# A change to a kernel

A Trainium2 kernel in Tile. Each change is traced through the code before it is run; then its result is given, and at the end why.

## The inputs

From the reference program:

~~~python
D_MODEL = 1024
BATCH = 1
SEQ = 256
DEPTH = 2
DN_ALPHA = (2.0 * DEPTH) ** 0.25
DN_BETA = (8.0 * DEPTH) ** -0.25
LN_EPS = 1e-5
NEG_INF = -1e30
D_FF = 256 * ((8 * D_MODEL // 3 + 255) // 256)
MACARON_WEIGHT = 0.5
CONV_CH = D_MODEL
CONV_WIDTH = 31
SSM_D_INNER = D_MODEL
SSM_HEAD_DIM = 64
SSM_HEADS = SSM_D_INNER // SSM_HEAD_DIM
SSM_GROUPS = 4
SSM_HEADS_PER_GROUP = SSM_HEADS // SSM_GROUPS
SSM_STATE = 128
SSM_CONV_WIDTH = 4
SSM_CHUNK = 256
SSM_CONV_DIM = SSM_D_INNER + 2 * SSM_GROUPS * SSM_STATE
NSA_HEAD_DIM = 64
NSA_HEADS = D_MODEL // NSA_HEAD_DIM
NSA_KV_HEADS = 4
NSA_GQA = NSA_HEADS // NSA_KV_HEADS
CMP_LEN = 32
CMP_STRIDE = 16
CMP_HIDDEN = 2 * NSA_HEAD_DIM
SEL_BLOCK = 64
N_SELECT = 16
WINDOW = 512
Q_BLOCK = 64
FORCED_SCORE = 1e4
ROPE_THETA = 10000.0
N_BRANCH = 3
A_IN = 2 * CONV_CH
B_IN = 2 * SSM_D_INNER + 2 * SSM_GROUPS * SSM_STATE + SSM_HEADS
C_IN = NSA_HEADS * NSA_HEAD_DIM + 6 * NSA_KV_HEADS * NSA_HEAD_DIM + 3 * NSA_HEADS
def setup_inputs(seed=0):
    out = dict(first_inputs(seed))
    for name, value in second_inputs(seed + 1).items():
        if name != "x":
            out[name + "_2"] = value
    return out
def setup_inputs(seed=0):
    import zlib
    import numpy as np
    out = dict(_drawn_inputs(seed))
    spreads = {}
    factors = {'ada_b': 8.0,
     'conv_a_b': 8.0,
     'norm_a_g': 8.0,
     'norm_a_b': 8.0,
     'ssm_conv_b': 8.0,
     'ssm_a_log': 2.668,
     'ssm_d': 6.433,
     'ssm_norm_w': 8.0,
     'cmp_pe_k': 8.0,
     'cmp_pe_v': 8.0,
     'cmp_k_w1': 8.0,
     'cmp_k_w2': 8.0,
     'cmp_v_w1': 4.925,
     'cmp_v_w2': 4.173,
     'norm_mix_2': 3.054,
     'att_q_norm_2': 8.0,
     'att_k_norm_2': 8.0,
     'att_sinks_2': 61.792,
     'm_head_norm_2': 7.019}
    for name, (base, spread) in spreads.items():
        noise = np.random.default_rng([zlib.crc32(name.encode()), seed]).standard_normal(out[name].shape)
        drawn = base * np.exp(spread * noise) if base else spread * noise
        out[name] = __import__('jax').numpy.asarray(drawn.astype(out[name].dtype))
    for name, factor in factors.items():
        out[name] = (out[name] * factor).astype(out[name].dtype)
    return out
~~~

## The kernel

This version passes the check below. Parts that the changes do not touch are left out, as marked.

~~~python
import itertools
import math
from contextlib import ExitStack
import numpy as np
import concourse.bass as bass
import concourse.tile as tile
from concourse import mybir
from concourse._compat import with_exitstack
F32 = mybir.dt.float32
F32R = mybir.dt.float32r
BF16 = mybir.dt.bfloat16
AF = mybir.ActivationFunctionType
# ... lines 13 to 15 left out
P = 128
T = 256
D = 1024
KT = 8
DEPTH = 2
ALPHA = (2.0 * DEPTH) ** 0.25
# ... lines 22 to 26 left out
C_ID = 0
C_CAUS = 128
C_STRICT = 256
C_TCAUS = 384
# ... lines 31 to 48 left out
PC_PEK = PC_SNW + 8
PC_PEV = PC_PEK + 16
# ... lines 51 to 60 left out
DW = D + 32
# ... lines 62 to 75 left out
@with_exitstack
def net_kernel(ctx, tc, a, out, dbg=None):
    nc = tc.nc
    V, S, G, E = nc.vector, nc.scalar, nc.gpsimd, nc.tensor
    const = ctx.enter_context(tc.tile_pool(name="const", bufs=1))
    wraw = ctx.enter_context(tc.tile_pool(name="wraw", bufs=4))
    wsp = ctx.enter_context(tc.tile_pool(name="wsp", bufs=4))
    big = ctx.enter_context(tc.tile_pool(name="big", bufs=1))
    ring = ctx.enter_context(tc.tile_pool(name="ring", bufs=2))
    small = ctx.enter_context(tc.tile_pool(name="small", bufs=2))
    dram = ctx.enter_context(tc.tile_pool(name="dram", bufs=1, space=bass.MemoryType.DRAM))
    p_y = ctx.enter_context(tc.tile_pool(name="p_y", bufs=1, space=PSUM))
    p_mm = ctx.enter_context(tc.tile_pool(name="p_mm", bufs=2, space=PSUM))
    p_tp = ctx.enter_context(tc.tile_pool(name="p_tp", bufs=2, space=PSUM))
    LIVE = 4
    def y_tile(i):
        return p_y.tile([P, 2, 512], F32, tag="y%d" % i, name="y%d" % i)
    def mm_tile():
        return p_mm.tile([P, 512], F32, tag="mm", name="mm")
    def tp_tile():
        return p_tp.tile([P, 512], F32, tag="tp", name="tp")
    def rt(tag, n, bufs, dt=F32):
        return ring.tile([P, n], dt, tag=tag, name=tag, bufs=bufs)
    def bt(tag, n, dt=F32):
        return big.tile([P, n], dt, tag=tag, name=tag)
    def f(ap):
        return ap.bitcast(F32)
    def bc(ap, n):
        return ap.unsqueeze(2).to_broadcast([ap.shape[0], ap.shape[1], n])
    def bm(ap, n):
        return ap.unsqueeze(1).to_broadcast([ap.shape[0], n, ap.shape[1]])
    def tsl(tt):
        return slice(tt * P, (tt + 1) * P)
    cst = const.tile([P, NCONST], F32, name="cst")
    S.dma_start(cst[:, :P], a["consts"][:, :P])
# ... lines 111 to 128 stand in the diff
    def sin_t(tt, n):
        return cst[:, C_SIN + tt * 64:C_SIN + tt * 64 + n]
    def load_half(src, half, raw=None):
        n = max(D, src.shape[-1] // 2)
        if raw is None:
            raw = wraw.tile([P, DW], F32, tag="raw", name="raw")[:, :n]
        state["load"] = nc.sync.dma_start(raw, src[:, half * n:(half + 1) * n])
        return raw
    def split_half(src, half, c, room=None, eng=V):
        raw = load_half(src, half)
        hi, lo = room() if room else (wsp.tile([P, DW], F32R, tag=t, name=t)[:, :raw.shape[-1]] for t in ("hi", "lo"))
        S.activation(hi, raw, AF.Copy)
        eng.tensor_tensor(lo, raw, f(hi), op=ALU.subtract)
        return tuple(x.rearrange("p (k c) -> p k c", c=c) for x in (hi, lo))
    def split(u):
        u.w = split_half(u.ch.src, u.half, u.c, u.early or u.room)
    def spare(i):
        t = bt(("xyh", "xyl", "e8b", "ca")[i], 2 * D, F32R)
        return t[:, :D], t[:, D:]
    def set_early(items):
        units = [it for it in items if isinstance(it, Unit)][:4]
        for i, u in enumerate(units):
            u.early = lambda i=i: spare(i)
        return units
    def split_early(units):
        for u in units:
            split(u)
            yield
    sides = []
    uid = itertools.count()
    def add_side(gen, rate, front=True):
        sides.insert(0 if front else len(sides), [gen, rate, 0.0])
        return gen
    def drain(gen):
        for _ in gen:
# ... lines 164 to 228 left out
    def tt_split(group, body, between, halves=1):
# ... lines 230 to 232 left out
        for j, (ch, half, c) in enumerate(group):
# ... lines 234 to 242 left out
        def second():
            for h in range(halves):
                for j, u in enumerate(held):
# ... lines 246 to 250 left out
        ch, st = Chunk(src), {}
# ... lines 252 to 258 left out
    def proj_rows(srcs, xT, evac, c=512, between=None, psf=None):
        st = {}
# ... lines 261 to 265 left out
        nh = len(group)
        def body(j, tt, _, w):
# ... lines 268 to 272 left out
            if j == nh - 1:
# ... lines 274 to 276 left out
        if between is not None:
            n0 = nh
            items += tt_split(group[:n0], body, between)
        for j in range(n0, nh):
# ... lines 281 to 303 left out
    def new_xT(tag="xT"):
        return tuple(bt(tag + s, KT * T, F32R).rearrange("p (k t) -> p k t", t=T) for s in "hl")
    def rows_to_T(row, tt, xT, k0=0, nk=KT, gcol=None, bcol=None):
        hi, lo = xT
        ts = tsl(tt)
        for q in range(0, nk, 4):
            n = min(4, nk - q)
            ps = tp_tile()
            for j in range(n):
                E.transpose(ps[:, j * P:(j + 1) * P], row[:, (q + j) * P:(q + j + 1) * P], ident)
            pv = ps[:, :n * P].rearrange("p (k t) -> p k t", t=P)
            ks = slice(k0 + q, k0 + q + n)
            if gcol is not None:
                u = rt("t2", 512, 3).rearrange("p (k t) -> p k t", t=P)
                for j in range(n):
                    gc = gcol[:, q + j:q + j + 1]
                    if bcol is None:
                        S.activation(u[:, j], pv[:, j], AF.Copy, scale=gc)
                    else:
                        S.activation(u[:, j], pv[:, j], AF.Identity, scale=gc, bias=bcol[:, q + j:q + j + 1])
                pv = u[:, :n]
            ia = S.activation(hi[:, ks, ts], pv, AF.Copy)
            iv = V.tensor_sub(lo[:, ks, ts], pv, f(hi[:, ks, ts]))
        return iv, ia
    def norm_T(norm, row, tt, xT, gcol, bcol=None):
        hi, lo = xT
# ... lines 330 to 335 left out
        def turn(p):
            tps[p] = tp_tile()[:, :w * P]
            for j in range(w):
                E.transpose(tps[p][:, tsl(j)], row[:, tsl(p * w + j)], ident)
        fill(0)
        turn(0)
        for p in range(n):
# ... lines 343 to 347 left out
            for j in range(w):
# ... lines 349 to 355 left out
                elif bcl is None:
                    S.activation(u[:, j], pv[:, j], AF.Copy, scale=gc)
                else:
                    S.activation(u[:, j], pv[:, j], AF.Identity, scale=gc, bias=bcl)
            ks = slice(p * w, (p + 1) * w)
            ia = S.activation(hi[:, ks, ts], u, AF.Copy)
            iv = V.tensor_sub(lo[:, ks, ts], u, f(hi[:, ks, ts]))
        return iv, ia
    def rsqrt_col(dst, src, scale, eps):
        V.tensor_scalar(dst, src, scale, eps, op0=ALU.mult, op1=ALU.add)
        G.tensor_tensor(dst, dst, mhalf[:, :dst.shape[1]], op=ALU.pow)
    def ln_stats(st, eps=1e-5):
# ... lines 368 to 373 left out
    crow = const.tile([P, D], F32, name="crow")
    growd = dram.tile([DEPTH * 3, D], F32, name="growd")
# ... lines 376 to 379 left out
    def silu_c():
        nc.sync.dma_start(crow[0:1], a["c"])
        for half in range(2):
            tp = tp_tile()
            hs = slice(half * 512, half * 512 + 512)
            E.matmul(tp, ones[0:1, :P], crow[0:1, hs], start=True, stop=True)
# ... lines 386 to 389 left out
        V.scalar_tensor_tensor(raw, raw, 1.0, crow, op0=ALU.mult, op1=ALU.mult, accum_out=col[:, k:k + 1])
    pace = {"after": ()}
    def ada_stream():
        for l, j in [(l, j) for l in range(DEPTH) for j in range(9)][2:]:
            col = const.tile([P, KT], F32, name="mod%d_%d" % (l, j))
# ... lines 395 to 401 left out
            if j % 3 == 2:
                yield
                tp = tp_tile()
                E.transpose(tp[0:KT, :P], col, ident)
                gr = rt("t1", T, 4)[0:KT, :P]
                S.activation(gr, tp[0:KT, :P], AF.Copy, scale=(1.0 if j == 5 else 0.5))
                nc.sync.dma_start(growd[l * 3 + j // 3].rearrange("(k p) -> k p", p=P), gr)
                mods[(l, j, "row")] = True
    def set_pace(r, after=None):
# ... lines 411 to 426 left out
        V.scalar_tensor_tensor(g, sc, 1.0, lg, op0=ALU.add, op1=ALU.mult)
        V.scalar_tensor_tensor(b, sc, 1.0, lb, op0=ALU.add, op1=ALU.mult)
        V.tensor_add(b, b, sh)
        return g, b
    hd = [dram.tile([P, D], F32, name="hd%d" % tt) for tt in range(2)]
    def row_pair():
        return [bt("row%d" % tt, D) for tt in range(2)]
# ... lines 434 to 445 left out
    class Ln:
        def __init__(self, l, i, y, src):
            self.l, self.i, self.y, self.src = l, i, y, src
            self.last = l == DEPTH - 1 and i == 2
# ... lines 450 to 460 left out
        def fetch(self):
            l, i = self.l, self.i
            need((l, 3 * i + 2, "row"))
# ... lines 464 to 467 left out
            late_load(self.grow, growd[l * 3 + i:l * 3 + i + 1].to_broadcast([P, D]))
            self.gr = []
            for q in range(2):
                yield
                self.gr.append(rt("t4", D, 2))
                late_load(self.gr[q], a["lnrow"][l, i, q:q + 1].to_broadcast([P, D]))
        def stats(self, tt):
            r, y = self.rows[tt], self.y[tt]
            st = small.tile([P, 2, 6], F32, tag="bnst", name="bnst")
            with behind(self.ins):
# ... lines 478 to 491 left out
                else:
                    self.norm[tt] = lambda cs: S.activation(r[:, cs], r[:, cs], AF.Identity, scale=rs, bias=nb)
# ... lines 494 to 497 left out
        def residual(self, tts=(0, 1)):
            with behind(self.ins):
                for tt in tts:
# ... lines 501 to 503 left out
                    S.activation(r, r, AF.Copy, scale=ALPHA)
# ... lines 505 to 534 left out
    def rms_norm(row, pre, eps, out, sq, prepare=None):
        ss = small.tile([P, 2], F32, tag="ss", name="ss")
        for half in range(2):
# ... lines 538 to 540 left out
            S.activation(sq[:, hs], row[:, hs], AF.Square, scale=pre / math.sqrt(D), accum_out=ss[:, half:half + 1])
# ... lines 542 to 544 left out
        return lambda cs: V.tensor_scalar(out[:, cs], row[:, cs], rs, pre, op0=ALU.mult, op1=ALU.mult)
# ... lines 546 to 553 left out
    def split_hidden(sg):
        hh, hl = new_hidden()
        sv = sg.rearrange("p (m t) -> p m t", t=T)
        S.activation(hh, sv, AF.Copy)
        V.tensor_sub(hl, sv, f(hh))
        return hh, hl
# ... lines 560 to 576 left out
    def first_hidden(srcs, xT, rows, between, hids):
# ... lines 578 to 581 left out
        def body(j, tt, _, w):
# ... lines 583 to 592 left out
            n = r.shape[1] // T
# ... lines 594 to 598 left out
    def hidden_T(r, tt, hids):
        tp = tp_tile()
        for m in range(2 * len(hids)):
            E.transpose(tp[:, tsl(m)], r[:, tsl(m)], ident)
        for i, hid in enumerate(hids):
            hh, hl = (x[:, :, tsl(tt)] for x in hid)
            tv = tp[:, i * T:(i + 1) * T].rearrange("p (m t) -> p m t", t=P)
            S.activation(hh, tv, AF.Copy)
            V.tensor_sub(hl, tv, f(hh))
# ... lines 608 to 644 left out
    def swiglu(st, ps):
        if not st:
            sg = rt("t2d", 512, 2)
            S.activation(sg, ps, AF.Silu)
            st.append(sg)
# ... lines 650 to 657 left out
    def relu2(st, ps):
        sg = rt("t2d", 512, 2)
        S.activation(sg, ps, AF.Relu)
        S.activation(sg, sg, AF.Square)
        return sg
    def rope_rows(dst, ps, cos, sin, n):
        pp = ps.shape[0]
        t1 = rt("rp", 512, 1).rearrange("p (n d) -> p n d", d=HD)[:pp, :n]
# ... lines 666 to 669 left out
    def stage():
        return rt("stk", 8 * P, 1, F32R).rearrange("p (n c) -> p n c", c=P)
    def stack_q(qrow, g):
        st = stage()
        for tt in range(2):
            row, sv = qrow[:, tt, 4 * g:4 * g + 4], st[:, 4 * tt:4 * tt + 4]
            S.activation(sv[:, :, 0:HD], row, AF.Copy)
            V.tensor_sub(sv[:, :, HD:P], row, f(sv[:, :, 0:HD]))
        yield
        qT = rt("q4", 4 * T, 2, F32R).rearrange("p (h t) -> p h t", t=T)
        for tt in range(2):
            ps = tp_tile()
            for j in range(4):
                E.transpose(ps[:, j * P:(j + 1) * P], f(st[:, 4 * tt + j]), ident)
            S.activation(qT[:, :, tsl(tt)], ps.rearrange("p (h t) -> p h t", t=P), AF.Copy)
        yield qT
    def stack_k(krow, g, nbr):
        st = stage()
        for tt in range(2):
            row, sv = krow[:, tt, :, g], st[:, 4 * tt:4 * tt + 2 * nbr]
            hi, lo = sv[:, 0:nbr], sv[:, nbr:2 * nbr]
            S.activation(hi[:, :, 0:HD], row, AF.Copy)
            S.activation(hi[:, :, HD:P], row, AF.Copy)
            V.tensor_sub(lo[:, :, 0:HD], row, f(hi[:, :, 0:HD]))
            G.tensor_copy(lo[:, :, HD:P], f(lo[:, :, 0:HD]))
        yield
        kT = rt("k4", 4 * T, 2, F32R)[:, :2 * nbr * T].rearrange("p (s b t) -> p s b t", s=2, t=T)
        for tt in range(2):
            ps = tp_tile()
            for j in range(2 * nbr):
                E.transpose(ps[:, j * P:(j + 1) * P], f(st[:, 4 * tt + j]), ident)
            S.activation(kT[:, :, :, tsl(tt)], ps[:, :2 * nbr * P].rearrange("p (s b t) -> p s b t", s=2, t=P), AF.Copy)
        yield kT
    def softplus_log(x, pp, al):
        e, u = al()[:pp], al()[:pp]
        S.activation(e, x, AF.Abs)
        S.activation(e, e, AF.Exp, scale=-1.0)
        yield
        V.tensor_scalar(u, e, LOG1P[-1], None, op0=ALU.mult)
        for n, c in enumerate(reversed(LOG1P[:-1])):
            V.scalar_tensor_tensor(u, u, c, e, op0=ALU.add, op1=ALU.mult)
# ... lines 711 to 723 stand in the diff
        for tt in range(2):
            E.transpose(tp[:, tsl(tt)], stk[:, tsl(tt)], ident)
        S.activation(rows, tp[:, :T].rearrange("p (a b) -> p a b", a=2), AF.Copy)
        return rows
    def quarters():
# ... lines 729 to 744 stand in the diff
        cp = tp_tile()
        E.matmul(cp[:, 0:T], kk[:, 0:P], qq, start=True, stop=True)
        E.matmul(cp[:, T:T + P], kk[:, P:T], qq[:, P:T], start=True, stop=True)
        cbm = rt("cbm", T + P, 1)
        mk = cst[:, C_CB01:C_CB01 + T]
        V.tensor_mul(cbm[:, 0:T], cp[:, 0:T], mk)
        V.tensor_mul(cbm[:, T:], cp[:, T:T + P], mk[:, 0:P])
        return cbm
    def decayed_sum(yv, sg, xv):
        E.matmul(yv[:, 0], sg[:, 0:P], xv(0), start=True, stop=True)
        E.matmul(yv[:, 1], sg[:, P:T], xv(0), start=True, stop=False)
        E.matmul(yv[:, 1], sg[:, T:], xv(1), start=False, stop=True)
    def att_scores(qT, kT, r0, tt, nbr, sink=None, prev_mask=None):
        nk = (tt + 1) * P
        ps = y_tile(1)
        pv = ps.rearrange("p r (b t) -> p r b t", t=T)[:, :, 0:nbr, 0:nk]
        for r in range(2):
            sv, qv = pv[:, r], qT[:, r0 + r, tsl(tt)]
            E.matmul(sv, qv, kT[:, 0, 0:nbr, 0:nk], start=True, stop=False)
            E.matmul(sv, qv, kT[:, 1, 0:nbr, 0:nk], start=False, stop=False)
            if prev_mask is not None and tt == 1:
                E.matmul(sv[:, :, 0:P], identb, bm(prev_mask, nbr), start=False, stop=False)
            E.matmul(sv[:, :, tsl(tt)], identb, bm(caus_b, nbr), start=False, stop=True)
        mx = small.tile([P, 2, 2], F32, tag="amx", name="amx")[:, :, 0:nbr]
        V.tensor_reduce(mx, pv, axis=AX.X, op=ALU.max)
        neg = small.tile([P, 2, 2], F32, tag="aneg", name="aneg")[:, :, 0:nbr]
        if sink is None:
            V.tensor_scalar(neg, mx, -0.125, None, op0=ALU.mult)
        else:
            sk = sink.unsqueeze(2)
            V.scalar_tensor_tensor(neg, mx, 0.125, sk, op0=ALU.mult, op1=ALU.max)
            V.tensor_scalar(neg, neg, -1.0, None, op0=ALU.mult)
        sums = small.tile([P, 2, 2], F32, tag="asum", name="asum", bufs=3)[:, :, 0:nbr]
        pr = rt("t4", D, 2).rearrange("p (r b t) -> p r b t", r=2, t=T)[:, :, 0:nbr, 0:nk]
        for r in range(2):
            for b in range(nbr):
                S.activation(pr[:, r, b], pv[:, r, b], AF.Exp, scale=0.125, bias=neg[:, r, b:b + 1],
                             accum_out=sums[:, r, b:b + 1])
        if sink is not None:
            es = small.tile([P, 2, 1], F32, tag="aes", name="aes")
            V.tensor_add(es, neg, sk)
            S.activation(es, es, AF.Exp)
            V.tensor_add(sums, sums, es)
        return pr, sums
    def att_transpose(pr, tt, nbr):
        pTs = []
        n = 2 * nbr
        for kt in range(tt + 1):
            tp = tp_tile()
            for r in range(2):
                for b in range(nbr):
                    E.transpose(tp[:, tsl(r * nbr + b)], pr[:, r, b, tsl(kt)], ident)
            pT = rt("t2", 512, 3)[:, :n * P]
            S.activation(pT, tp[:, :n * P], AF.Copy)
# ... lines 799 to 804 left out
    def compress(l, st, i):
        pc = pcols[l]
        z = st["z"]
        c0 = (PC_PEK, PC_PEV)[i]
        blk = rt("t4", D, 2)[:, :960].rearrange("p (j h n) -> p j h n", h=4, n=NCMP)
        for j in range(16):
            S.activation(blk[:, j], z[:, :, bass.ds(2 * j, NCMP, step=16)], AF.Identity, bias=pc[:, c0 + j:c0 + j + 1])
# ... lines 812 to 814 left out
        ps = tp_tile()[:, :60]
# ... lines 816 to 818 left out
        S.activation(x, ps, AF.Copy)
        S.activation(u, ps, AF.Square)
        yield
        V.tensor_scalar(u, u, 0.044715, 1.0, op0=ALU.mult, op1=ALU.add)
        V.tensor_mul(u, u, x)
        S.activation(u, u, AF.Tanh, scale=math.sqrt(2.0 / math.pi))
        yield
        V.scalar_tensor_tensor(u, u, 1.0, x, op0=ALU.add, op1=ALU.mult)
        if i == 0:
            V.tensor_scalar(u, u, 0.5, None, op0=ALU.mult)
            yield
            tp = tp_tile()
# ... lines 831 to 835 left out
            yield
            tp2 = tp_tile()
            E.transpose(tp2[:, 0:60], kst[0:60].rearrange("p a b -> p (a b)"), ident[0:60, 0:60])
            kc = bt("kc", T)[:, 0:60]
            S.activation(kc, tp2[:, 0:60], AF.Copy)
            st["kc"] = kc
        else:
            rep = rt("t2", 512, 3).rearrange("p (g r n) -> p g r n", g=4, r=4)
            G.memset(rep, 0.0)
            V.tensor_scalar(rep[:, :, :, 0:NCMP],
                            u.rearrange("p (h n) -> p h n", n=NCMP).unsqueeze(2).to_broadcast([P, 4, 4, NCMP]),
                            0.5, None, op0=ALU.mult)
            yield
            tp = tp_tile()
            for g in range(4):
                E.matmul(tp[:, g * HD:(g + 1) * HD], rep[:, g].rearrange("p r n -> p (r n)"),
                         pc[:, PC_W2V:PC_W2V + HD], start=True, stop=True)
            vc = bt("vc", T)
            S.activation(vc, tp[:, :T], AF.Copy)
            st["vc"] = vc
        yield
    def small_project(l, st, ps):
        pc = pcols[l]
        al = quarters()
        stk, gt = al(), al()
        G.memset(stk, 0.0)
        it = S.activation(gt[64:112], ps[64:112, :T], AF.Tanh, scale=0.5)
        V.tensor_scalar(stk[64:112], gt[64:112], 0.5, 0.5, op0=ALU.mult, op1=ALU.add)
        x = gt[0:16]
        S.activation(x, ps[0:16, :T], AF.Identity, bias=pc[0:16, PC_DTB:PC_DTB + 1])
        for lp in softplus_log(x, 16, al):
            yield
        V.scalar_tensor_tensor(stk[0:16], x, 0.0, lp, op0=ALU.max, op1=ALU.add)
        an = small.tile([P, 1], F32, tag="an", name="an")
        with behind([it]):
            S.activation(an[0:16], pc[0:16, PC_ALG:PC_ALG + 1], AF.Exp)
# ... lines 872 to 879 stand in the diff
    def cmp_scores(st, qT, g, tt):
        gate = st["rows"][:, tt, 64:112].rearrange("p (h b) -> p h b", b=3)[:, 4 * g:4 * g + 4, 0]
        sp = tp_tile()[:, :60]
        for r in range(4):
            E.matmul(sp[:, r * NCMP:(r + 1) * NCMP], f(qT[:, r, tsl(tt)]), st["kc"][:, g * NCMP:(g + 1) * NCMP],
                     start=True, stop=True)
        sc = rt("t1", T, 4)[:, :60].rearrange("p (h n) -> p h n", n=NCMP)
        madd = cst[:, C_CMPADD + tt * NCMP:C_CMPADD + (tt + 1) * NCMP]
        m01 = cst[:, C_CMP01 + tt * NCMP:C_CMP01 + (tt + 1) * NCMP]
        V.scalar_tensor_tensor(sc, sp.rearrange("p (h n) -> p h n", n=NCMP), 0.125, bm(madd, 4), op0=ALU.mult, op1=ALU.add)
        mx = small.tile([P, 4], F32, tag="cmx", name="cmx")
        V.tensor_reduce(mx, sc, axis=AX.X, op=ALU.max)
        V.tensor_sub(sc, sc, bc(mx, NCMP))
        S.activation(sc, sc, AF.Exp)
        pcp = rt("t1", T, 4)[:, :P].rearrange("p (r n) -> p r n", n=32)
        G.memset(pcp, 0.0)
        V.tensor_reduce(mx, sc, axis=AX.X, op=ALU.add)
        V.reciprocal(mx, mx)
        V.tensor_mul(mx, mx, gate)
        V.tensor_mul(sc, sc, bc(mx, NCMP))
        V.tensor_mul(pcp[:, :, 0:NCMP], sc, bm(m01, 4))
        return pcp
    def cmp_transpose(pcp):
        tp = tp_tile()[:, :P]
        E.transpose(tp, pcp.rearrange("p r n -> p (r n)"), ident)
        pcT = rt("pct", P, 2)
        S.activation(pcT, tp, AF.Copy)
        return pcT
    def nsa_values(st, g, tt, rp, pTs, sums, pcT, orow):
        h0 = 4 * g + 2 * rp
        gates = st["rows"][:, tt, 64:112].rearrange("p (h b) -> p h b", b=3)
        vb = rt("t1", T, 4)[:, :P].rearrange("p (r d) -> p r d", d=HD)
        blk = cst[:, C_BLK + rp * P:C_BLK + (rp + 1) * P].rearrange("p (r d) -> p r d", d=HD)
        G.tensor_tensor(vb, blk, bm(st["vc"][:, g * HD:(g + 1) * HD], 2), op=ALU.mult)
        o = tp_tile()
# ... lines 915 to 925 left out
    def pipeline(prep, units, scores, values, out):
# ... lines 927 to 938 left out
        for k, (g, tt, rp) in enumerate(units):
# ... lines 940 to 982 left out
        yield from pipeline(prep, [(g, tt, rp) for g in range(4) for tt in range(2) for rp in range(2)],
                            scores, values, outp)
    def conv_side(l, st):
# ... lines 986 to 988 left out
        for i in range(4):
# ... lines 990 to 993 left out
            for m in range(2):
                k = 2 * i + m
                av = st["av"][i][:, m * T:(m + 1) * T]
                S.activation(ca[:, k], av, AF.Identity, scale=caw[:, k, 30:31], bias=cab[:, k:k + 1])
# ... lines 998 to 1006 left out
    def conv_items(l, i, xTf, st):
# ... lines 1008 to 1010 left out
        def gate(ps):
            force(st["conv_gen"], lambda: st["conv"] >= i - 1)
            t = rt("av", 512, 2)
            S.activation(t, ps, AF.Tanh, scale=0.5)
            V.scalar_tensor_tensor(t, t, 1.0, hold["v"], op0=ALU.add, op1=ALU.mult)
            S.activation(t, t, AF.Copy, scale=0.5)
            st["av"][i] = t
        return proj_cols(a["wval"][l, i], xTf, val) + proj_cols(a["wgt"][l, i], xTf, gate)
    def conv_norm(l, st):
        ca = st["ca"]
        rows = row_pair()
        st["crow"] = rows
        for tt in range(2):
            tps = []
            for q in range(2):
                tp = tp_tile()
                for j in range(4):
                    E.transpose(tp[:, tsl(j)], ca[:, q * 4 + j, tsl(tt)], ident)
# ... lines 1029 to 1035 left out
            for q in range(2):
                S.activation(rows[tt][:, q * 512:(q + 1) * 512], tps[q], AF.Identity, scale=rs, bias=nb)
            yield
    def conv_operand(l, st, xa, tt):
        pc = pcols[l]
        nag, nab = pc[:, PC_NAG:PC_NAG + 8], pc[:, PC_NAB:PC_NAB + 8]
        row = st["crow"][tt]
        for q in range(2):
            tp = tp_tile()
            sv, th = (rt("t2", 512, 3).rearrange("p (k t) -> p k t", t=P) for _ in range(2))
            for j in range(4):
                k = q * 4 + j
                E.transpose(tp[:, tsl(j)], row[:, tsl(k)], ident)
            for j in range(4):
                k = q * 4 + j
                S.activation(sv[:, j], tp[:, tsl(j)], AF.Identity, scale=nag[:, k:k + 1], bias=nab[:, k:k + 1])
            S.activation(th, sv, AF.Tanh, scale=0.5)
            V.scalar_tensor_tensor(th, th, 1.0, sv, op0=ALU.add, op1=ALU.mult)
            ks = slice(q * 4, q * 4 + 4)
            hi, lo = xa[0][:, ks, tsl(tt)], xa[1][q][:, :, tsl(tt)]
            S.activation(hi, th, AF.Copy, scale=0.5)
            V.scalar_tensor_tensor(lo, th, 0.5, f(hi), op0=ALU.mult, op1=ALU.subtract)
            yield
    def ssm_conv(l, ps, ks):
        pc = pcols[l]
        cw = pc[:, PC_SCW:PC_SCW + 64].rearrange("p (k w) -> p k w", w=4)
        cb = pc[:, PC_SCB:PC_SCB + 16]
        ac, t = rt("sac", 512, 2), rt("sth", 512, 1)
        for m in range(2):
            k = ks[m]
            pv, av = ps[:, m * T:(m + 1) * T], ac[:, m * T:(m + 1) * T]
            S.activation(av, pv, AF.Identity, scale=cw[:, k, 3:4], bias=cb[:, k:k + 1])
            for j in range(3):
                s = 3 - j
                V.scalar_tensor_tensor(av[:, s:T], pv[:, 0:T - s], cw[:, k, j:j + 1], av[:, s:T],
                                       op0=ALU.mult, op1=ALU.add)
        S.activation(t, ac, AF.Tanh, scale=0.5)
        S.activation(ac, ac, AF.Copy, scale=0.5)
        V.scalar_tensor_tensor(ac, t, 1.0, ac, op0=ALU.add, op1=ALU.mult)
        return ac
    def ssm_items(l, g, xTf, st):
        def bcev(ps):
            force(st["ssd_gen"], lambda: st["ssd_in"] >= g)
            st["bc", g] = ssm_conv(l, ps, (8 + g, 12 + g))
        def xsev(ps):
            st["xs", g] = ssm_conv(l, ps, (2 * g, 2 * g + 1))
        return proj_cols(a["wbc"][l, g], xTf, bcev) + proj_cols(a["wxs"][l, g], xTf, xsev)
    def ssd_side(l, st):
        dsk = small.tile([P, 16], F32, tag="dsk", name="dsk")
        late_load(dsk, a["dskip"][l:l + 1].to_broadcast([P, 16]))
        yrow = row_pair()
        st["yrow"] = yrow
        for g in range(4):
# ... lines 1089 to 1095 stand in the diff
            tp = tp_tile()
            for tt in range(2):
                for j in range(2):
                    E.transpose(tp[:, tsl(2 * tt + j)], xg[:, j * T + tt * P:j * T + (tt + 1) * P], ident)
            for tt in range(2):
                tv = tp[:, tt * T:(tt + 1) * T].rearrange("p (h d) -> p h d", d=HD)
                V.tensor_mul(xdt[:, tt], tv, bc(rows[:, tt, hs], HD))
                V.tensor_mul(yrow[tt][:, cs].rearrange("p (h d) -> p h d", d=HD), tv, bc(dsk[:, hs], HD))
            st["ssd_in"] = g + 1
# ... lines 1105 to 1111 stand in the diff
                    for tt in range(2):
                        ys = yrow[tt][:, (4 * g + r - 1) * HD:(4 * g + r) * HD]
                        V.tensor_add(ys, ys, yv[:, tt])
                prev = sg
                yield
            st["ssd"] = g + 1
    def ssm_gate(st, half, tt, ps):
        cs = slice(half * 512, (half + 1) * 512)
        force(st["ssd_gen"], lambda: st["ssd"] >= 2 * half + 2)
        t = rt("t2d", 512, 2)
        S.activation(t, ps, AF.Tanh, scale=0.5)
        V.scalar_tensor_tensor(t, t, 1.0, ps, op0=ALU.add, op1=ALU.mult)
        ys = st["yrow"][tt][:, cs]
        V.tensor_mul(ys, ys, t)
    def gated(t, py, mg, k, mode, xo):
        mv = mg[:, k:k + 2].rearrange("p k t -> p (k t)")
        if mode == "first":
            V.scalar_tensor_tensor(mv, t, 1.0, py, op0=ALU.add, op1=ALU.mult)
            return
        V.scalar_tensor_tensor(t, t, 1.0, py, op0=ALU.add, op1=ALU.mult)
        V.tensor_add(mv, mv, t)
        if mode == "last":
            hi, lo = (xo[x][k // 4][:, k % 4:k % 4 + 2].rearrange("p k t -> p (k t)") for x in "hl")
            S.activation(hi, mv, AF.Copy, scale=0.5)
            V.scalar_tensor_tensor(lo, mv, 0.5, f(hi), op0=ALU.mult, op1=ALU.subtract)
    def merge_items(wg, wy, xTf, xyf, mgf, mode, xo, nk=KT, xk=0, pre=None):
        items = []
        for i in range(4):
            st = {}
            def gev(ps, st=st):
                st["t"] = rt("t2d", 512, 2)
                S.activation(st["t"], ps, AF.Tanh, scale=0.5)
            def yev(ps, st=st, i=i):
                gated(st["t"], ps, mgf(), 2 * i, mode, xo)
            gi = proj_cols(wg[i], xTf, gev)
            if pre and i < 2:
# ... lines 1148 to 1169 left out
    def out_items(wo, xo, nxt):
        y = {}
        nx = nxt(y)
        def op(k):
            return lambda: tuple([None] * k + [xo[s][k // 4][:, k % 4]] for s in "hl")
# ... lines 1175 to 1185 left out
    def mixer1(l, src, nxt):
        st = {"av": {}, "conv": 0, "ssd_in": 0, "ssd": 0}
# ... lines 1188 to 1194 left out
        def kv_evac(br):
            def ev(tt, ps):
                kv = ps.rearrange("p (h d) -> p h d", d=HD)
                S.activation(st["vrow"][:, tt, br], kv[:, 4:8], AF.Copy)
# ... lines 1199 to 1207 left out
        def kc_evac(i):
            def ev(ps):
# ... lines 1210 to 1215 left out
                for hh in range(2):
                    hv = pv[hh * HD:(hh + 1) * HD]
                    S.activation(zv[0:HD, :, hh], hv, AF.Copy)
                    S.activation(zv[HD:P, :, hh, 0:T - 1], hv[:, :, 1:T], AF.Copy)
# ... lines 1220 to 1258 left out
        def conv_ops():
            yield from conv_norm(l, st)
            hi = bt("ca", KT * T, F32R).rearrange("p (k t) -> p k t", t=T)
            lo = [bt(t, n, F32R)[:, :4 * T].rearrange("p (k t) -> p k t", t=T) for t, n in (("zc", 4 * T), ("vrow", 1040))]
            for tt in range(2):
                yield from conv_operand(l, st, (hi, lo), tt)
            xy["a"] = (hi, [lo[k // 4][:, k % 4] for k in range(KT)])
# ... lines 1266 to 1297 left out
        items += m_b[:10] + [conv_end] + m_b[10:]
        o_items, nx = out_items(a["wo"][l], xo, nxt)
        n = 10
        items += [lambda: xo.update(xo_tiles())] + m_a[:n] + [lambda: start_fetch(nx)] + m_a[n:]
        items.insert(len(items) - 7, lambda: early(nx, 2, 0.5))
        return items + o_items, nx
    def norm_rope(dst, ps, tt, n, gain):
        sq = rt("t2", 512, 3).rearrange("p (n d) -> p n d", d=HD)[:, :n]
        S.activation(sq, ps, AF.Square)
        ss = small.tile([P, 8], F32, tag="hss", name="hss")[:, :n]
        V.tensor_reduce(ss, sq, axis=AX.X, op=ALU.add)
        rsqrt_col(ss, ss, 1.0 / HD, 1e-6)
        V.tensor_mul(dst, ps, bm(gain, n))
        yield
        V.tensor_mul(dst, dst, bc(ss, HD))
        cos = bm(cst[:, C_COS2 + tt * 16:C_COS2 + tt * 16 + 16], n)
        sin = cst[:, C_SIN2 + tt * 16:C_SIN2 + tt * 16 + 16]
        t1 = small.tile([P, 8, 16], F32, tag="pr1", name="pr1")[:, :n]
        V.tensor_mul(t1[:, :, 0:8], dst[:, :, 8:16], bm(sin[:, 0:8], n))
        V.tensor_mul(t1[:, :, 8:16], dst[:, :, 0:8], bm(sin[:, 8:16], n))
        V.tensor_mul(dst[:, :, 0:16], dst[:, :, 0:16], cos)
        V.tensor_add(dst[:, :, 0:16], dst[:, :, 0:16], t1)
        yield
    def mlstm_gates(l, st, ps):
        gb, gf = (qcols[l][0:4, QC_GB + j:QC_GB + j + 1] for j in range(2))
        area = bt("ca", 2 * D)
        cuts = iter(range(8))
        def al():
            i = next(cuts) * T
            return area[:, i:i + T]
        stk, ix, fx = al(), al()[0:4], al()[0:4]
        G.memset(stk, 0.0)
        S.activation(ix, ps[0:4, :T], AF.Identity, bias=gb)
        S.activation(fx, ps[0:4, T:], AF.Identity, bias=gf)
        for lp in softplus_log(fx, 4, al):
            yield
# ... lines 1334 to 1345 stand in the diff
        yield
    def swa_side(l, st, xc):
        orow = {}
        def prep(g):
            for qT in stack_q(st["qrow"], g):
                yield
            for kT in stack_k(st["krow"], g, 1):
                if kT is None:
                    yield
            yield qT, kT
        def scores(ops, g, tt, rp):
            h0 = 4 * g + 2 * rp
            pr, sums = att_scores(ops[0], ops[1], 2 * rp, tt, 1, sink=st["sink"][:, h0:h0 + 2], prev_mask=strict_b)
            return pr, sums, 1, None
        def values(g, tt, rp, pTs, sums, extra):
            if rp == 0:
                orow[0] = rt("aor", T, 2).rearrange("p (h d) -> p h d", d=HD)
            o = tp_tile()
            att_values(o, pTs, tt, 1, lambda b, kt: st["vrow"][:, kt, g])
            cf = small.tile([P, 2], F32, tag="cf2", name="cf2")
            V.reciprocal(cf, sums.rearrange("p r b -> p (r b)"))
            V.tensor_mul(orow[0][:, 2 * rp:2 * rp + 2], o[:, 0:P].rearrange("p (r d) -> p r d", d=HD), bc(cf, HD))
        def outp(g, tt):
            rows_to_T(orow[0].rearrange("p h d -> p (h d)"), tt, xc(), k0=2 * g, nk=2)
        yield from pipeline(prep, [(g, tt, rp) for g in range(2) for tt in range(2) for rp in range(2)],
# ... lines 1371 to 1384 stand in the diff
                yp = tp_tile()[:, :260].rearrange("p (a c) -> p a c", a=2)
                decayed_sum(yp, prev, lambda tt: vm[:, tt, p])
                hs = tsl(p)
                den = small.tile([P, 2], F32, tag="den", name="den")
                ss = small.tile([P, 2], F32, tag="mss", name="mss")
                sq = rt("t1", T, 4)
                S.activation(den, yp[:, :, P], AF.Abs)
                V.tensor_max(den, den, rows[:, :, 32 + p])
                V.reciprocal(den, den)
                for tt in range(2):
                    V.tensor_scalar(hm[tt][:, hs], yp[:, tt, 0:P], den[:, tt:tt + 1], None, op0=ALU.mult)
                    S.activation(sq[:, 0:P], hm[tt][:, hs], AF.Square, accum_out=ss[:, tt:tt + 1])
                rsqrt_col(ss, ss, 1.0 / P, 1e-6)
                yield
                for tt in range(2):
                    V.scalar_tensor_tensor(hm[tt][:, hs], hm[tt][:, hs], ss[:, tt:tt + 1], so[:, tt, hs],
                                           op0=ALU.mult, op1=ALU.mult)
            prev = sg
            yield
        for tt in range(2):
            rows_to_T(hm[tt], tt, xm(), k0=4, nk=4, gcol=qcols[l][:, QC_MH:QC_MH + 4])
            yield
    def mixer2(l, src, nxt):
        st = {}
        xy, xo = {}, {}
        xTf = lambda: src.xT
        def begin():
            rg = small.tile([P, 136], F32, tag="qgain", name="qgain", bufs=1)
            late_load(rg, a["qrow"][l:l + 1].to_broadcast([P, 136]))
            st.update(qg=rg[:, 0:64], kg=rg[:, 64:128], sink=rg[:, 128:136])
            st["krow"] = bt("kc", T).rearrange("p (a b h d) -> p a b h d", a=2, b=1, d=HD)
            st["vrow"] = bt("vc", T).rearrange("p (a h d) -> p a h d", a=2, d=HD)
            st["qrow"] = bt("grow", D).rearrange("p (a h d) -> p a h d", a=2, d=HD)
        def rotate(gen):
            next(gen)
            st["rot"] = st.get("rot", []) + [add_side(gen, 0.5)]
        def kv_evac(tt, ps):
# ... lines 1422 to 1424 left out
            S.activation(st["if"][:, tt], ps[:, T:T + 8], AF.Copy)
            S.activation(st["vrow"][:, tt], kv[:, 2:4], AF.Copy)
# ... lines 1427 to 1429 left out
        def if_turn():
            tp = tp_tile()
            for j in range(2):
                for tt in range(2):
                    E.transpose(tp[0:4, j * T + tt * P:j * T + (tt + 1) * P], st["if"][:, tt, 4 * j:4 * j + 4], ident)
            st["sm"] = add_side(mlstm_gates(l, st, tp), 1.0)
        def qk_evac(i):
            def ev(ps):
                if i == 0:
                    st["qk"] = bt("zc", 4 * T).rearrange("p (h t) -> p h t", t=T)
                S.activation(st["qk"][:, 2 * i:2 * i + 2], ps.rearrange("p (m t) -> p m t", t=T), AF.Copy,
                             scale=(0.125 if i == 0 else 1.0))
            return ev
        def v_evac(tt, ps):
            if tt == 0:
                st["vm"] = bt("vrow", 1040).rearrange("p (a h c) -> p a h c", a=2, h=4)
                G.memset(st["vm"][:, :, :, P:], 1.0)
            S.activation(st["vm"][:, tt, :, 0:P], ps.rearrange("p (h d) -> p h d", d=P), AF.Copy)
        def o_evac(tt, ps):
            if tt == 0:
                st["so"] = bt("e4", D).rearrange("p (a c) -> p a c", a=2)
            S.activation(st["so"][:, tt], ps, AF.Tanh, scale=0.5)
            V.tensor_scalar(st["so"][:, tt], st["so"][:, tt], 0.5, 0.5, op0=ALU.mult, op1=ALU.add)
# ... lines 1453 to 1460 left out
        def ga_evac(i):
            def ev(ps):
                if i == 0:
                    st["ga"] = bt("ca", 2 * D)
                S.activation(st["ga"][:, i * 512:(i + 1) * 512], ps, AF.Tanh, scale=0.5)
# ... lines 1466 to 1485 left out
        qk = proj_cols(a["wqkm"][l, 0], xTf, qk_evac(0)) + proj_cols(a["wqkm"][l, 1], xTf, qk_evac(1))
        n = 1
        items += qk[:n] + [if_turn] + qk[n:]
# ... lines 1489 to 1501 left out
    class First:
        def __init__(self):
            self.pre = []
        def start(self, cols, rows, hids):
# ... lines 1506 to 1510 left out
            sh, sc = (const.tile([P, KT], F32, name="mod0_%d" % j) for j in range(2))
            hi, lo = self.xT = new_xT()
# ... lines 1513 to 1527 left out
            def operand(q):
# ... lines 1529 to 1531 left out
                S.activation(u[:, 0], xt[:, k], AF.Identity, scale=sc[:, k:k + 1], bias=sh[:, k:k + 1])
                k += 1
                V.tensor_scalar(u[:, 1], xt[:, k], sc[:, k:k + 1], sh[:, k:k + 1], op0=ALU.mult, op1=ALU.add)
                ia = S.activation(hi[:, ks], u, AF.Copy)
                iv = V.tensor_sub(lo[:, ks], u, f(hi[:, ks]))
                self.ins = (iv, ia)
            for h in range(2):
                ys = y_tile(h).rearrange("p a c -> p (a c)")
                for k in range(4):
                    for tt in range(2):
                        E.transpose(ys[:, k * T + tt * P:k * T + (tt + 1) * P], self.rows[tt][:, tsl(4 * h + k)], ident)
                for k in (0, 2):
                    S.activation(xt[:, 4 * h + k:4 * h + k + 2], ys[:, k * T:(k + 2) * T].rearrange("p (k t) -> p k t", t=T),
                                 AF.Copy)
            ps = [[tp_tile(), tp_tile()], [mm_tile(), mm_tile()]]
# ... lines 1547 to 1551 left out
            for q in range(4):
# ... lines 1553 to 1555 left out
                for c in range(NFIRST):
# ... lines 1557 to 1560 left out
                    for c0, tt, r in late:
                        hidden_T(r, tt, [hids[c0]])
# ... lines 1563 to 1566 left out
            self.finish = lambda: [hidden_T(r, tt, [hids[c0]]) for c0, tt, r in late]
            for u in self.pre:
                split(u)
        def residual(self):
            load_constants()
            load_pcol(0)
            with behind(self.ins):
                for tt in range(2):
                    S.activation(self.rows[tt], self.rows[tt], AF.Copy, scale=ALPHA)
    prog = []
    cur = First()
    def ffn_section(cols, down, nj, act, rows, nxt, tiles):
# ... lines 1579 to 1581 left out
        us = [i for i, it in enumerate(items) if isinstance(it, Unit)]
# ... lines 1583 to 1589 left out
    def mixer_section(fn, l, nxt, tiles=0.0):
# ... lines 1591 to 1593 left out
        if tiles:
            units = [i for i, it in enumerate(items) if isinstance(it, Unit)]
# ... lines 1596 to 1604 left out
    for l in range(DEPTH):
# ... lines 1606 to 1663 left out
    for l in range(DEPTH):
# ... lines 1665 to 1672 left out
        if l + 1 < DEPTH:
# ... lines 1674 to 1678 left out
        if l + 1 < DEPTH:
# ... lines 1680 to 1682 left out
def _pack_w(w, c=256):
    k, m = w.shape
    v = w.reshape(k // P, P, m // c, c // P, P).transpose(2, 1, 3, 0, 4)
    return np.ascontiguousarray(v).reshape(m // c, P, (k // P) * c)
def _pack_k(w):
    k, c = w.shape
# ... lines 1689 to 1699 left out
def _pack_x2(w):
    k, m = w.shape
    return np.ascontiguousarray(w.reshape(k // 256, 2, P, m).transpose(0, 2, 1, 3)).reshape(k // 256, P, 2 * m)
def _pack_x4(w):
    k, n = w.shape
# ... lines 1705 to 1707 left out
def _consts():
# ... lines 1709 to 1711 left out
    c[:, C_ID:C_ID + P] = np.eye(P, dtype=f4)
    c[:, C_CAUS:C_CAUS + P] = np.where(i[None, :] <= i[:, None], 0.0, NEG)
    c[:, C_STRICT:C_STRICT + P] = np.where(i[None, :] > i[:, None], 0.0, NEG)
    c[:, C_TCAUS:C_TCAUS + P] = np.where(i[None, :] >= i[:, None], 0.0, NEG)
# ... lines 1716 to 1742 left out
def _layout(d):
    f4 = np.float32
    L = DEPTH
# ... lines 1746 to 1756 left out
    b0, c0, g0 = 2048, 2048 + 3088, 2048 + 3088 + 2608
# ... lines 1758 to 1767 left out
    o["wq"] = pk(_pack_x4, wi[:, :, c0:c0 + 1024])
    o["wkc"] = pk(_pack_w, wi[:, :, c0 + 1024:c0 + 1536])
    o["wkv"] = pk(_pack_x4, wi[:, :, c0 + 1536:c0 + 2560]).reshape(L, 2, 2, P, 2048)
# ... lines 1771 to 1823 left out
def _build(arrays, dbg_shapes=None):
    import concourse.bacc as bacc
    nc = bacc.Bacc("TRN2", target_bir_lowering=False, num_devices=1, dynamic_dma_scratch_size=2048)
    args = {k: nc.dram_tensor("in_%s_dram" % k, v.shape, mybir.dt.from_np(v.dtype), kind="ExternalInput").ap()
# ... lines 1828 to 1841 left out
~~~

## The check

Each version is built for the chip and then run in the instruction-level simulator with its race detector on. The run must end, and the outputs must be finite and agree with the reference within bounds. A version can fail by a data race, a semaphore race, a deadlock, NaN or inf, wrong values, a read of memory that it has not written, or a refusal by the build. The simulator fills memory that was never written with NaN and refuses most reads of bytes that still belong to an earlier tile. Tile gives a tile its slot at its first write; tiles of one tag take their slots in the order in which the code first writes them, while other ready work may be reordered; a deadlock over slots is found when the kernel is built.

## Change 1, to the kernel above

~~~diff
--- before.py
+++ after.py
@@ -111,18 +111,16 @@
     adb = const.tile([P, DEPTH, 72], F32, name="adb")
     lncols = const.tile([P, DEPTH, 48], F32, name="lncols")
     ident = cst[:, C_ID:C_ID + P]
-    identr = const.tile([P, 16], F32R, name="identr")
-    V.tensor_copy(identr, ident[:, 0:16])
     ones = const.tile([P, T], F32, name="ones")
     V.memset(ones, 1.0)
     mhalf = const.tile([P, 8], F32, name="mhalf")
     V.memset(mhalf, -0.5)
-    masks = const.tile([P, 4, P], BF16, name="masks")
-    identb, caus_b, strict_b, tcaus_b = (masks[:, i] for i in range(4))
+    masks = const.tile([P, 3, P], BF16, name="masks")
+    identb, caus_b, strict_b = (masks[:, i] for i in range(3))
     def load_constants():
         late_load(lncols, a["lncol"])
         late_load(cst[:, P:], a["consts"][:, P:])
-        for i, c0 in enumerate((C_ID, C_CAUS, C_STRICT, C_TCAUS)):
+        for i, c0 in enumerate((C_ID, C_CAUS, C_STRICT)):
             V.tensor_copy(masks[:, i], cst[:, c0:c0 + P])
     def cos_t(tt, n):
         return cst[:, C_COS + tt * 64:C_COS + tt * 64 + n]
@@ -711,13 +709,15 @@
             if n == 5:
                 yield
         yield u
-    def split_row(x, pp):
-        t = rt("ahl", 2 * (T + P), 1, F32R).rearrange("p (a c) -> p a c", a=2)
-        hi, lo = t[0:pp, 0], t[0:pp, 1]
-        S.activation(hi[:, 0:T], x, AF.Copy)
-        V.tensor_sub(lo[:, 0:T], x, f(hi[:, 0:T]))
-        V.tensor_copy(t[0:pp, :, T:], f(t[0:pp, :, P:T]))
-        return hi, lo
+    decd = [dram.tile([16, T], F32, name="decd%d" % i) for i in range(4)]
+    def keep_rows(st, x, i):
+        st["dec"] = decd[i][0:x.shape[0]]
+        S.dma_start(st["dec"], x)
+    def decay_rows(st, h):
+        t = rt("dec", 2 * T, 3)
+        for j in range(2):
+            S.dma_start(t[:, j * T:(j + 1) * T], st["dec"][h + j:h + j + 1].to_broadcast([P, T]))
+        st["dec", h], st["dec", h + 1] = t[:, 0:T], t[:, T:]
     def to_rows(stk):
         rows = rt("smrow", 2 * P, 1).rearrange("p (a c) -> p a c", a=2)
         tp = tp_tile()
@@ -729,16 +729,11 @@
         ts = [rt("t4", D, 2) for _ in range(2)]
         it = iter([t[:, i * T:(i + 1) * T] for t in ts for i in range(4)])
         return lambda: next(it)
-    def decay(h, hl, nh, brow, cbm):
-        sp = tp_tile()[:, :T + P]
-        sel = identr[0:nh, h:h + 1].to_broadcast([nh, P])
-        E.matmul(sp, sel, hl[0], start=True, stop=False)
-        E.matmul(sp, sel, hl[1], start=False, stop=False)
-        E.matmul(sp[:, 0:P], identb, tcaus_b, start=False, stop=False)
-        E.matmul(sp[:, T:T + P], identb, tcaus_b, start=False, stop=True)
+    def decay(row, brow, cbm):
         sg = rt("seg", T + P, 2)
-        S.activation(sg[:, 0:T], sp[:, 0:T], AF.Exp, bias=brow[:, 0])
-        S.activation(sg[:, T:], sp[:, T:], AF.Exp, bias=brow[:, 1])
+        S.activation(sg[:, 0:T], row, AF.Relu, scale=-1.0, bias=brow[:, 0])
+        S.activation(sg[:, T:], row[:, P:T], AF.Relu, scale=-1.0, bias=brow[:, 1])
+        S.activation(sg, sg, AF.Exp, scale=-1.0)
         V.tensor_mul(sg, sg, cbm)
         return sg
     def causal_pairs(kk, qq):
@@ -872,8 +867,8 @@
         da, acs = al()[0:16], al()[0:16]
         V.tensor_scalar(da, stk[0:16], an[0:16], -1.0, op0=ALU.mult, op1=ALU.mult)
         V.tensor_tensor_scan(acs, ones[0:16], da, 0.0, op0=ALU.mult, op1=ALU.add)
-        S.activation(stk[32:48], acs, AF.Copy, scale=-1.0)
-        st["hl"] = split_row(acs, 16)
+        S.activation(stk[32:48], acs, AF.Copy)
+        keep_rows(st, acs, l)
         yield
         st["rows"] = to_rows(stk)
         yield
@@ -1089,7 +1084,9 @@
             while ("xs", g) not in st:
                 yield
             bcT, xg = st["bc", g], st["xs", g]
-            rows, hl = st["rows"], st["hl"]
+            rows = st["rows"]
+            for j in range(0, 4, 2):
+                decay_rows(st, 4 * g + j)
             cbm = causal_pairs(bcT[:, 0:T], bcT[:, T:])
             xdt = rt("xdt", 512, 1).rearrange("p (a h d) -> p a h d", a=2, d=HD)
             hs, cs = slice(4 * g, 4 * g + 4), slice(g * T, (g + 1) * T)
@@ -1105,7 +1102,8 @@
             yield
             prev = None
             for r in range(5):
-                sg = decay(4 * g + r, hl, 16, rows[:, :, 32 + 4 * g + r:33 + 4 * g + r], cbm) if r < 4 else None
+                h = 4 * g + r
+                sg = decay(st["dec", h], rows[:, :, 32 + h:33 + h], cbm) if r < 4 else None
                 if prev is not None:
                     yv = tp_tile()[:, :P].rearrange("p (a c) -> p a c", a=2)
                     decayed_sum(yv, prev, lambda tt: xdt[:, tt, r - 1])
@@ -1334,12 +1332,13 @@
         V.scalar_tensor_tensor(lp, fx, 0.0, lp, op0=ALU.min, op1=ALU.subtract)
         bs, mx = al()[0:4], al()[0:4]
         V.tensor_tensor_scan(bs, ones[0:4], lp, 0.0, op0=ALU.mult, op1=ALU.add)
-        V.tensor_sub(stk[0:4], ix, bs)
-        V.tensor_tensor_scan(mx, ones[0:4], stk[0:4], 0.0, op0=ALU.mult, op1=ALU.max)
+        V.tensor_sub(ix, ix, bs)
+        V.tensor_scalar(stk[0:4], ix, -1.0, None, op0=ALU.mult)
+        V.tensor_tensor_scan(mx, ones[0:4], ix, 0.0, op0=ALU.mult, op1=ALU.max)
         V.tensor_add(bs, bs, mx)
         S.activation(stk[32:36], bs, AF.Exp, scale=-1.0)
         V.tensor_scalar(mx, mx, -1.0, None, op0=ALU.mult)
-        st["hl"] = split_row(mx, 4)
+        keep_rows(st, mx, DEPTH + l)
         yield
         yield
         st["rows"] = to_rows(stk)
@@ -1371,14 +1370,17 @@
                             scores, values, outp)
     def mlstm_side(l, st, xm):
         hm = row_pair()
-        qk, vm, rows, hl, so = st["qk"], st["vm"], st["rows"], st["hl"], st["so"]
+        qk, vm, rows, so = st["qk"], st["vm"], st["rows"], st["so"]
+        for j in range(0, 4, 2):
+            decay_rows(st, j)
+        yield
         prev = None
         for h in range(5):
             sg = None
             if h < 4:
                 pb = (h % 2) * HD
                 cbm = causal_pairs(qk[pb:pb + HD, 2 + h // 2], qk[pb:pb + HD, h // 2])
-                sg = decay(h, hl, 4, rows[:, :, h:h + 1], cbm)
+                sg = decay(st["dec", h], rows[:, :, h:h + 1], cbm)
             if prev is not None:
                 yield
                 p = h - 1
~~~

### Trace

1. The diff, hunk by hunk.
 - Constants: `identr` removed, `masks` shrinks from 4 to 3 planes, `tcaus_b` gone.
 - `split_row` (tag `ahl`) is replaced by four DRAM tiles `decd0..3` of [16, 256], `keep_rows`, and `decay_rows` (new ring tag `dec`, 512 columns, 3 bufs).
 - `decay` loses its tp PSUM tile and four matmuls; it takes a row AP and does Relu, Relu, Exp, then the multiply by `cbm`.
 - `small_project`: `stk[32:48]` holds +acs instead of -acs; `keep_rows(st, acs, l)`.
 - `ssd_side`: two `decay_rows` calls per group; keys `("dec", h)`.
 - `mlstm_gates`: `ix` is updated in place, `stk[0:4]` is negated, `keep_rows(st, mx, DEPTH + l)`.
 - `mlstm_side`: two `decay_rows` calls, one added `yield`, the new `decay` call.

2. Masks. `masks` has planes 0..2, unpacked by `range(3)` and filled by three constants. The printed readers are `identb`, `caus_b` and `strict_b` in `att_scores` and `swa_side`; the printed uses of `tcaus_b` and `identr` were all in the old `decay`. Left-out lines might hold another use, but none is printed.

3. SSM sign. The old value was exp(acs[t] - acs[s]), with bias -acs[s]. The new bias is `rows[:, :, 32 + h]` = +acs[s], and Relu computes relu(-acs[t] + acs[s]). `da` is -exp(..)·dt with dt a softplus, so acs falls with t. For t >= s the argument is nonnegative and Relu leaves it alone; Exp with scale -1 gives exp(acs[t] - acs[s]). The values agree.

4. mLSTM sign. The old value was exp((i_s - b_s) - m_t). Now `ix` = i - b, `stk[0:4]` = -(i - b), and `mx` is the running max of `ix`, negated before `keep_rows`. The row holds -m_t, so relu(m_t - (i_s - b_s)) is formed. m_t is a running max over s <= t, so the argument is nonnegative for allowed pairs. Exp(-that) matches. `V.tensor_add(bs, bs, mx)` still runs before the negation, so `stk[32:36]` keeps its value.

5. Does losing the -1e30 mask let forbidden pairs through? For t < s the Relu output is at least 0, so sg lies in [0, 1], finite. `causal_pairs` forms `cbm` with `V.tensor_mul(cbm[:, 0:T], cp[:, 0:T], mk)` and the diagonal block with `mk[:, 0:P]`, where `mk` is `C_CB01`. The filling line is left out; the name and the two slices fit a 0/1 causal mask, 128 triangular columns then ones. A finite value times a zero stays zero, so no inf·0 can arise. This closes on the printed use.

6. Block shapes. `sg` is [P, 384]. Columns 0:256 take s in tile 0 against t 0..255 with `brow[:, 0]`, a [P, 1]. Columns 256:384 take s in tile 1 against `row[:, P:T]`, 128 wide, with `brow[:, 1]`. That is what `decayed_sum` reads as `sg[:, 0:P]`, `sg[:, P:T]`, `sg[:, T:]`. All operands are SBUF fp32, legal for ScalarE, and the in-place Exp with an immediate scale is too. The Trainium skill's ScalarE page gives func(scale·in + bias) with a per-partition bias, which is exactly the form used.

7. DRAM writes and reads. `keep_rows` writes all 16 (or 4) rows of `decd[i][0:x.shape[0]]` with shape [16, 256] or [4, 256], matching `acs` and `mx`. SSM indices are 0, 1; mLSTM indices 2, 3. First trip, g=0: calls with h=0 and 2 read rows 0..3. Middle, g=2: rows 8..11. Last, g=3: rows 12..15, inside 16. mLSTM reads rows 0..3 of 4. Nothing unwritten is read. The broadcast form `[h:h+1].to_broadcast([P, T])` is the one already used on `growd`.

8. Could a row DMA read DRAM before the write lands? Both go out on the ScalarE queue, and the Trainium skill's DMA page says one queue does not order two DMAs; only the completion semaphore does. `decd` is a pool tile, so the write-then-read overlap is a tracked dependency, and the wait is generated. The raw queue order is not relied on.

9. Which name is read when? `st["dec"]` (string) and `("dec", h)` (tuple) are distinct keys. In both gate functions `keep_rows` precedes the `yield` that leads to `st["rows"] = to_rows(stk)`, and each consumer already takes `st["rows"]` before calling `decay_rows`. No missing key.

10. Slots of `dec`, three of them. g=0 writes tiles 0, 1 to slots 0, 1. g=1 writes tile 2 to slot 2 and tile 3 to slot 0, which waits for heads 0 and 1 of g=0. Those Relus are traced during r=0 and r=1 of g=0, before g=1 starts. g=3 ends on tiles 6, 7, whose predecessors 3, 4 are read in g=1 and g=2. Every awaited reader stands earlier in code, so no cycle. At r=4 the conditional expression evaluates no `st["dec", h]`.

11. Sources held by the outgoing DMA. `acs` lies in a `t4` quarter and `mx` in the `ca` area. Both tiles are released only after that DMA has read, so a later `t4` or `bt("ca", ...)` writer waits. For its data the DMA waits only on the earlier scan or negation. No loop forms.

12. PSUM. One tp tile per `decay` disappears, along with its matmuls; `causal_pairs` and the sums keep theirs. Pressure falls, and no accumulation group is left open, since the whole group went.

13. Space. `dec` adds 3·2048 = 6144 bytes per partition; `ahl` gave back 3072, the mask plane 256, `identr` 64. The net is about 2.7 KiB more, small; the total cannot be formed from the printed lines.

14. The added `yield` in `mlstm_side` comes after `st` has been read and before `prev = None`. It delays the head loop by one step; the driver's force logic is left out, and no printed line counts its steps.

15. Weighing. Signs, indices, slots and names close. The riskiest new access is the broadcast read of `decd` after its write, closed by the tracked pool tile. What remains is a modest chance that SBUF is full or that the left-out mask differs. The forecast is a pass.

Verdict before the run: it passes the check (chance of passing: 84 in 100).

### Result

The version passed the check. It also gave the right result on a Trainium2 chip.

## Why change 1 passed

A near version produced NaN or inf:

~~~text
NonfiniteError: dt.float32@dec_3273_set:[[512, 128], [1, 256]]_acted has 7698 nonfinite elements, 23.492431640625%
~~~

From that version to this one:

~~~diff
--- before.py
+++ after.py
@@ -732,7 +732,8 @@
     def decay(row, brow, cbm):
         sg = rt("seg", T + P, 2)
-        S.activation(sg[:, 0:T], row, AF.Exp, bias=brow[:, 0])
-        S.activation(sg[:, T:], row[:, P:T], AF.Exp, bias=brow[:, 1])
-        V.scalar_tensor_tensor(sg, sg, 2.0, cbm, op0=ALU.min, op1=ALU.mult)
+        S.activation(sg[:, 0:T], row, AF.Relu, scale=-1.0, bias=brow[:, 0])
+        S.activation(sg[:, T:], row[:, P:T], AF.Relu, scale=-1.0, bias=brow[:, 1])
+        S.activation(sg, sg, AF.Exp, scale=-1.0)
+        V.tensor_mul(sg, sg, cbm)
         return sg
     def causal_pairs(kk, qq):
@@ -867,5 +868,5 @@
         V.tensor_scalar(da, stk[0:16], an[0:16], -1.0, op0=ALU.mult, op1=ALU.mult)
         V.tensor_tensor_scan(acs, ones[0:16], da, 0.0, op0=ALU.mult, op1=ALU.add)
-        S.activation(stk[32:48], acs, AF.Copy, scale=-1.0)
+        S.activation(stk[32:48], acs, AF.Copy)
         keep_rows(st, acs, l)
         yield
@@ -1332,6 +1333,7 @@
         bs, mx = al()[0:4], al()[0:4]
         V.tensor_tensor_scan(bs, ones[0:4], lp, 0.0, op0=ALU.mult, op1=ALU.add)
-        V.tensor_sub(stk[0:4], ix, bs)
-        V.tensor_tensor_scan(mx, ones[0:4], stk[0:4], 0.0, op0=ALU.mult, op1=ALU.max)
+        V.tensor_sub(ix, ix, bs)
+        V.tensor_scalar(stk[0:4], ix, -1.0, None, op0=ALU.mult)
+        V.tensor_tensor_scan(mx, ones[0:4], ix, 0.0, op0=ALU.mult, op1=ALU.max)
         V.tensor_add(bs, bs, mx)
         S.activation(stk[32:36], bs, AF.Exp, scale=-1.0)
~~~

With the `tcaus_b` plane gone, `decay` no longer masks the pairs with t < s before `AF.Exp`, and there the exponent can be positive and large. The line that keeps the full-width block finite is `S.activation(sg[:, 0:T], row, AF.Relu, scale=-1.0, bias=brow[:, 0])`. It holds the argument at 0 or above, so `AF.Exp` with `scale=-1.0` stays between 0 and 1, and `cbm` then removes the forbidden pairs. For allowed pairs the argument is already nonnegative, since `acs` falls with t and `mx` is a running maximum, so their values stand.

The near version ran `AF.Exp` straight on `row` and put its bound, `V.scalar_tensor_tensor(sg, sg, 2.0, cbm, op0=ALU.min, op1=ALU.mult)`, after it. The message names an activation result over a `dec` operand, 7698 of 128 x 256 = 32768 elements (23.49%): the Exp overflowed on the full-width block before the minimum could act. Whether that call was the SSM or the mLSTM one is not named. The rule comes from the message: a nonfinite intermediate fails, even if a later line would bound it.

In the kernel before the change, the `tcaus_b` matmuls added the mask in PSUM before Exp. The sign changes in `stk` and `ix` belong to the Relu form, since `brow` must now hold its term with the sign flipped: `acs` in the SSM and -(i - b) in the mLSTM.

The trace in hindsight. The forecast was right. Step 5 decided it: it asked what happens to pairs with t < s once the mask is gone and found `sg` within 0 and 1, which is exactly what the near version lacked. Steps 3 and 4 supplied the other half, that Relu changes no allowed pair. The space count recomputes: 6144 - 3072 - 256 - 64 = 2752 bytes. Step 5 rested on the left-out filling of `C_CB01`, and step 8 on Tile tracking the DRAM tile; the passing check settles both for this version in the simulator. The open doubt over SBUF space in step 15 is settled by the build. The chip run gave right values as well.

To carry over. When an additive mask before Exp is replaced by a multiply after it, check that the exponent of each masked pair is bounded before Exp; a minimum placed after Exp leaves an infinite intermediate, which this check refuses.
